# A change to a kernel

A Trainium2 kernel in raw Bass. Each change is traced through the code before it is run; then its result is given, and at the end why.

## The inputs

From the reference program:

~~~python
D_MODEL = 1024
BATCH = 1
SEQ = 1024
DEPTH = 1
GRID_W = 64
CTX_LEN = 256
D_MIX = D_MODEL
D_MLSTM = D_MIX // 2
D_CONV = D_MIX - D_MLSTM
M_HEADS = 4
V_DIM = D_MLSTM // M_HEADS
QK_DIM = V_DIM // 2
D_QK = M_HEADS * QK_DIM
N_GATES = 4 * M_HEADS
CHUNK = 128
CONV_WIDTH = 31
N_EXPERTS = 64
TOP_K = 8
D_EXPERT = D_MODEL // 4
D_SHARED = D_EXPERT
ROUTE_SCALE = 2.5
EXPERT_BLOCK = 128
EPS = 1e-6
IN_SPLITS = (D_QK, 2 * D_QK, 2 * D_QK + D_MLSTM, 2 * D_QK + 2 * D_MLSTM,
             2 * D_QK + 2 * D_MLSTM + N_GATES, 2 * D_QK + 2 * D_MLSTM + N_GATES + D_CONV)
D_IN = 2 * D_QK + 2 * D_MLSTM + N_GATES + 2 * D_CONV
CHUNK_2 = 64
LEFT_CHUNKS = 8
BAND = LEFT_CHUNKS + 1
ATTN_HEADS = 8
HEAD_DIM = 64
D_ATTN = ATTN_HEADS * HEAD_DIM
MAX_REL = 256
REL_FUTURE = CHUNK_2 - 1
N_REL = REL_FUTURE + MAX_REL + 1
D_SSM = D_MODEL // 2
SSM_GROUP = 16
SSM_GROUPS = D_SSM // SSM_GROUP
SSM_STATE = 64
STEP_MIN = 0.001
STEP_MAX = 0.1
N_BRANCH = 2
N_GROUPS = 4
TOP_K_2 = 2
def setup_inputs(seed=0):
    out = dict(first_inputs(seed))
    for name, value in second_inputs(seed + 1).items():
        if name != "x":
            out[name + "_2"] = value
    return out
def setup_inputs(seed=0):
    import zlib
    import numpy as np
    out = dict(_drawn_inputs(seed))
    spreads = {}
    factors = {'conv_ln_b': 2.819,
     'mix_norm_gain_2': 3.657,
     'b_gate_2': 8.0,
     'q_gain_2': 8.0,
     'k_gain_2': 5.985,
     'rel_bias_2': 5.44,
     'ssm_lambda_re_2': 64.0,
     'ssm_log_step_2': 18.887,
     'ssm_b_re_2': 31.728,
     'ssm_b_im_2': 24.624,
     'ssm_c_re_2': 28.848,
     'ssm_c_im_2': 24.952,
     'b_glu_2': 23.275,
     'group_bias_2': 46.705,
     'expert_bias_2': 33.413,
     'ssm_lambda_im_2': 6.289,
     'ffn_norm_gain_2': 4.721}
    for name, (base, spread) in spreads.items():
        noise = np.random.default_rng([zlib.crc32(name.encode()), seed]).standard_normal(out[name].shape)
        drawn = base * np.exp(spread * noise) if base else spread * noise
        out[name] = jnp.asarray(drawn.astype(out[name].dtype))
    for name, factor in factors.items():
        out[name] = (out[name] * factor).astype(out[name].dtype)
    return out
~~~

## The kernel

This version passes the check below. Parts that the changes do not touch are left out, as marked.

~~~python
import math
from contextlib import ExitStack
import concourse.bass as bass
from concourse import mybir
F32 = mybir.dt.float32
F32R = mybir.dt.float32r
I32 = mybir.dt.int32
ACT = mybir.ActivationFunctionType
ALU = mybir.AluOpType
AX_X = mybir.AxisListType.X
P = 128
D = 1024
# ... lines 13 to 24 left out
D_CONV = 512
C_GB = C_GA + D_CONV
KC = D_CONV // P
# ... lines 28 to 32 left out
NCOL = STEPS * 2 * H1
# ... lines 34 to 48 left out
def setup(nc, A, out):
# ... lines 50 to 52 left out
    s.psum = nc.alloc_psum_tensor("psum", [P, 8 * 512], F32)
    s.bank = [s.psum[:, i * 512:(i + 1) * 512] for i in range(8)]
# ... lines 55 to 60 left out
    s.convw = sb("convw", [P, TAPS * KC])
# ... lines 62 to 182 left out
def stage_condition(s):
    nc, A = s.nc, s.A
    with nc.sbuf_tensor("v1", [P, P], F32) as v1, nc.sbuf_tensor("v2", [18, P], F32) as v2, \
            nc.sbuf_tensor("v3", [TAPS * KC, P], F32) as v3, \
# ... lines 187 to 197 left out
        with nc.Block() as block:
# ... lines 199 to 223 left out
            def _(pe):
# ... lines 225 to 228 left out
                pe.transpose(s.bank[0][:, 256:256 + TAPS * KC], v3[:, :],
                             s.ident[0:TAPS * KC, 0:TAPS * KC]).then_inc(vecs_turned, 1)
# ... lines 231 to 277 left out
            def _(dve):
# ... lines 279 to 281 left out
                c.then(dve.tensor_copy(s.convw[:, :], s.bank[0][:, 256:256 + TAPS * KC]))
# ... lines 283 to 392 left out
def stage_project(s):
# ... lines 394 to 398 left out
    for kind, _, _ in plan:
# ... lines 400 to 404 left out
    with nc.sbuf_tensor("b_gt", [P, 2, N_GT], F32) as b_gt:
# ... lines 406 to 413 left out
        with nc.Block() as block, nc.sbuf_tensor("w_gt", [P, KD, N_GT], F32) as w_gt, \
# ... lines 415 to 471 left out
            def _(dve):
# ... lines 473 to 476 left out
                def taps(count):
                    nonlocal taps_done
                    for _ in range(min(count, TAPS * (n_sig // 2) - taps_done)):
                        m, tap = divmod(taps_done, TAPS)
                        w = s.convw[:, tap * KC + m:tap * KC + m + 1]
# ... lines 482 to 683 left out
    s.first_norm = FirstNorm(s)
def mixer_inputs(s):
    nc = s.nc
    sb = lambda name, shape: s.mixer.enter_context(nc.sbuf_tensor(name, shape, F32))
    s.first_norm.stage(s.mixer_weights.load_first)
    s.gates = sb("gates", [P, STEPS, N_GT])
    s.qkT = sb("qkT", [P, 4, T + CTX])
    s.k_tok = sb("k_tok", [P, STEPS, D_QK])
    s.v_aug = sb("v_aug", [P, STEPS, H1, DV + 1])
    s.sig_o = s.x[:, NT // 2:NT, :].rearrange("p t (a n) -> p (t a) n", a=2)
    s.upad, s.y = sb("upad", [P, ROWS, GRID + 2 * PAD]), sb("conv_y", [P, KC, T])
    s.E, s.EM, s.MX, s.EI, s.EN, s.WS, s.EA = (sb(n, [P, STEPS, 2, H1]) for n in ("E", "EM", "MX", "EI", "EN", "WS", "EA"))
    s.M = sb("M", [P, STEPS + 1, 2, H1])
    s.NMT = sb("NMT", [NCOL, P])
    s.hs = sb("hs", [P, NT * H1])
    s.second_sum = nc.dram_tensor("moe1_second", (T, D), F32, kind="Internal").ap()
    stage_project(s)
def stage_mlstm(s):
    nc = s.nc
    pairs = [(j, d, k) for j in range(STEPS) for d in range(2) for k in range(H1 // 2)]
    P0 = NC * H1
    PS = (STEPS - 1) * H1
    NV = len(pairs) - P0
    W = DV + 1
    s.h = s.x[:, 0:NT // 2, :].rearrange("p t (a n) -> p (t a) n", a=2)
    tile_of = lambda j, d: bwd_tile(j) if d else fwd_tile(j)
    finished = lambda j: [t for t in range(NT) if max(t + NC, STEPS - 1 - t) == j]
    N, INVERT, SCALE = 512, 0, 2 * KC + 4
    sqy = s.hT[:, 0:KC, :]
    s.rstd_y = s.hcT.rearrange("p k c -> p (k c)")[:, 1024:1024 + T]
    halves = [(n, m) for n in range(2) for m in range(KC)]
    piece = lambda i: s.rstd_y[:, i * P:(i + 1) * P]
    lanes = lambda i: slice(i * DK, (i + 1) * DK)
    with ExitStack() as stack:
        sb = lambda n, shape: stack.enter_context(nc.sbuf_tensor(n, shape, F32))
        neg_mask, decay, pt = sb("neg_mask", [P, 2, P]), sb("decay", [P, 2, H1, P]), sb("pt", [P, 2, 2, P])
        wv, state, inter, hsum = (sb(n, [P, 2, 2, W]) for n in ("wv", "c_state", "inter", "hsum"))
        dn, EA2 = sb("dn", [P, 2, 2, 2]), sb("EA2", [P, STEPS, 2, H1 // 2])
        of_head, of_group, group_of = sb("of_head", [NCOL, H1]), sb("of_group", [NCOL, 2 * STEPS]), sb("group_of", [NCOL, 2 * STEPS])
        NM_high, NM_low = (sb(f"NM_{n}", [NCOL, P]) for n in ("high", "low"))
        NM4 = [sb(f"NM4_{n}", [NCOL, H1, P]) for n in ("high", "low")]
        R = lambda ap: ap.bitcast(F32R)
        masks_set, maxima_set, maxima_done, masked, exp_ready = (sem(s, f"m_{x}") for x in ("masks_set", "maxima_set", "maxima_done", "masked", "exp_ready"))
        scores_done, pt_ready, wv_ready, local_done, state_moved = (sem(s, f"m_{x}") for x in ("scores_done", "pt_ready", "wv_ready", "local_done", "state_moved"))
        num_done, inter_ready, combined = (sem(s, f"m_{x}") for x in ("num_done", "inter_ready", "combined"))
        mean_done, centred, squared, var_done, var_read = (sem(s, f"y_{x}") for x in ("mean_done", "centred", "squared", "var_done", "var_read"))
        y_inv, y_root, y_done, out_done = (sem(s, f"y_{x}") for x in ("inv", "root", "done", "out_done"))
        sq = sb("m_sq", [P, P])
        zeros, zeros_set, zeros_stored = sb("zeros", [P, 512]), sem(s, "m_zeros_set"), sem(s, "m_zeros_stored")
        both = lambda first: s.psum[:, first * 512:(first + 2) * 512].rearrange("p (i n) -> p i n", i=2)
        out_banks = lambda v: 2 + 2 * (v % 2)
        with nc.Block() as block:
            @block.sync
            def _(sp):
                sp.wait_ge(zeros_set, 1)
                for i in range(2 * NT):
                    t, a = divmod(i, 2)
                    sp.dma_start(s.second_sum[t * P:(t + 1) * P, a * 512:(a + 1) * 512], zeros[:, :]).then_inc(zeros_stored, 16)
                sp.wait_ge(zeros_stored, 16 * 2 * NT)
            @block.gpsimd
            def _(pool):
                c = s.pool_c
                pool.memset(zeros[:, :], 0.0).then_inc(zeros_set, 1)
                for p, (j, d, k) in enumerate(pairs[:PS]):
                    if p == 2:
                        c.link(pool, pool.memset(neg_mask[:, :, :], 0.0))
                        pool.affine_select(out=neg_mask[:, 0, :], in_=neg_mask[:, 0, :], compare_op=ALU.is_ge, fill=NEG,
                                           base=0, pattern=[[1, P]], channel_multiplier=-1).then_inc(masks_set, 1)
                        pool.affine_select(out=neg_mask[:, 1, :], in_=neg_mask[:, 1, :], compare_op=ALU.is_ge, fill=NEG,
                                           base=0, pattern=[[-1, P]], channel_multiplier=1).then_inc(masks_set, 1)
                    if p >= 2:
                        pool.wait_ge(local_done, p - 1)
                    for i in range(2):
                        h = 2 * k + i
                        pool.tensor_scalar(wv[:, p % 2, i, :], s.v_aug[:, tile_of(j, d), h, :], s.WS[:, j, d, h:h + 1],
                                           None, ALU.mult).then_inc(wv_ready, 1)
            @block.tensor
            def _(pe):
                def maxima(g):
                    for i in range(2):
# ... lines 764 to 769 stand in the diff
                    for i in range(2):
                        last = pe.matmul(s.bank[i][:, 0:P], s.qkT[lanes(i), 2 + k, t0:t0 + P], s.qkT[lanes(i), k, t0:t0 + P],
                                         start=True, stop=True)
                    last.then_inc(scores_done, 1)
                for n, m in halves:
                    last = pe.matmul(s.bank[2 + n][:, :], s.ones[:, :], s.y[:, m, n * N:(n + 1) * N], start=(m == 0), stop=(m == KC - 1))
                    if m == KC - 1:
                        last.then_inc(mean_done, 1)
                for p, (j, d, k) in enumerate(pairs):
                    v = p - P0
                    if v in (-4, -3):
                        n = v + 4
                        for m in range(KC):
                            pe.wait_ge(squared, n * KC + m + 1)
                            last = pe.matmul(s.bank[4 + n][:, :], s.ones[:, :], sqy[:, m, n * N:(n + 1) * N], start=(m == 0), stop=(m == KC - 1))
                        last.then_inc(var_done, 1)
                    if v == 0:
                        pe.wait_ge(centred, 2 * KC)
                    if v == 1:
                        pe.wait_ge(var_read, 2)
                    if v == -1:
                        pe.wait_ge(maxima_set, 1)
                        maxima(0)
                        scores(0)
                    if v >= 0:
                        t0, bank = tile_of(j, d) * P, out_banks(v)
                        if v >= 2:
                            pe.wait_ge(combined, v - 1)
                        pe.wait_ge(state_moved, p - H1 + 1)
# ... lines 799 to 804 stand in the diff
                        for i in range(2):
                            last = pe.matmul(s.bank[bank + i][:, 0:W], pt[:, v % 2, i, :], s.v_aug[:, tile_of(j, d), 2 * k + i, :],
                                             start=True, stop=True)
                        last.then_inc(num_done, 1)
                        if v % 2 == 0 and v + 2 < NV:
                            pe.wait_ge(masked, v // 2 + 1)
                            maxima(v // 2 + 1)
                    if p < PS:
                        pe.wait_ge(wv_ready, 2 * (p + 1))
                        if p >= 1:
                            pe.wait_ge(state_moved, p)
                        for i in range(2):
                            h = 2 * k + i
                            last = pe.matmul(s.bank[7][lanes(i), 0:W], s.k_tok[:, tile_of(j, d), h * DK:(h + 1) * DK],
                                             wv[:, p % 2, i, :], start=True, stop=True)
                        last.then_inc(local_done, 1)
            @block.scalar
            def _(act):
                def exps(g):
                    j, d, _ = pairs[P0 + 2 * g]
                    act.wait_ge(masked, g + 1)
                    for h in range(H1):
                        one = decay[:, g % 2, h, :]
                        act.activation(one, one, ACT.Exp, bias=s.E[:, j, d, h:h + 1]).then_inc(exp_ready, 1)
                def square(t, h):
                    s.act_c.then(act.activation(sq[:, :], s.h[:, t, h * DV:(h + 1) * DV], ACT.Square, accum_out=s.hs[:, t * H1 + h:t * H1 + h + 1]))
                for i, (n, m) in enumerate(halves):
                    act.wait_ge(centred, i + 1)
                    act.activation(sqy[:, m, n * N:(n + 1) * N], s.y[:, m, n * N:(n + 1) * N], ACT.Square).then_inc(squared, 1)
                exps(0)
                for v in range(NV):
                    j, d, k = pairs[P0 + v]
                    if v % 2 == 1 and v + 1 < NV:
                        exps(v // 2 + 1)
                    act.wait_ge(num_done, v + 1)
                    if v >= 2:
                        act.wait_ge(combined, v - 1)
                    for i in range(2):
                        h = 2 * k + i
                        act.activation(inter[:, v % 2, i, :], s.bank[out_banks(v) + i][:, 256:256 + W], ACT.Copy,
                                       scale=s.EI[:, j, d, h:h + 1]).then_inc(inter_ready, 1)
                    ended = [(t, h) for t in finished(j - 1) for h in range(H1)]
                    r = v % H1
                    for t, h in ended[2 * r:2 * r + 2]:
                        act.wait_ge(state_moved, H1 * j)
                        s.act_c.wait(act)
                        square(t, h)
                    if v == SCALE - 2:
                        act.wait_ge(y_inv, 2 * KC)
                        act.activation(s.rstd_y, s.rstd_y, ACT.Sqrt).then_inc(y_root, 1)
                act.wait_ge(out_done, 1)
                for t in finished(STEPS - 1):
                    for h in range(H1):
                        s.act_c.wait(act)
                        square(t, h)
                s.act_c.wait(act)
            @block.vector
            def _(dve):
                c = s.dve_c
                heads = lambda i: s.EA[lanes(i), :, :, :].rearrange("p j d (k i) -> p (j d k) i", i=2)[:, :, i]
                unit = s.ident[0:NCOL, 0:NCOL]
                c.then(dve.memset(state[:, :, :, :], 0.0))
                for i in range(2):
                    c.then(dve.tensor_copy(EA2[lanes(i), :, :, :].rearrange("p j d k -> p (j d k)"), heads(i)))
                c.then(dve.tensor_reduce(of_group[:, :], unit.rearrange("p (g h) -> p g h", h=H1), AX_X, ALU.add))
                c.link(dve, dve.tensor_reduce(of_head[:, :], unit.rearrange("p (g h) -> p h g", h=H1), AX_X, ALU.add))
                c.then(dve.tensor_copy(R(group_of[:, :]), of_group[:, :]))
                c.link(dve, dve.tensor_copy(R(NM_high[:, :]), s.NMT[:, :]))
                c.link(dve, dve.tensor_tensor(R(NM_low[:, :]), s.NMT[:, :], NM_high[:, :], ALU.subtract))
                for h in range(H1):
                    for to, of in zip(NM4, (NM_high, NM_low)):
                        c.then(dve.tensor_scalar(R(to[:, h, :]), of[:, :], of_head[:, h:h + 1], None, ALU.mult))
                c.wait(dve)
                dve.sem_inc(maxima_set, 1)
                for n, m in halves:
                    if m == 0:
                        dve.wait_ge(mean_done, n + 1)
                    y = s.y[:, m, n * N:(n + 1) * N]
                    dve.scalar_tensor_tensor(y, s.bank[2 + n][:, :], -1.0 / D_CONV, y, ALU.mult, ALU.add).then_inc(centred, 1)
                def mask(g):
# ... lines 885 to 898 left out
                for p, (j, d, k) in enumerate(pairs):
# ... lines 900 to 904 left out
                    if v >= 0:
                        dve.wait_ge(inter_ready, 2 * (v + 1))
                        H, D2 = hsum[:, v % 2, :, :], dn[:, v % 2, :, :]
                        dve.tensor_tensor(H, both(out_banks(v))[:, :, 0:W], inter[:, v % 2, :, :], ALU.add).then_inc(combined, 1)
# ... lines 909 to 932 left out
                    if INVERT <= v < INVERT + 2 * KC:
                        dve.wait_ge(var_read, 2)
                        dve.reciprocal(piece(v - INVERT), piece(v - INVERT)).then_inc(y_inv, 1)
                    if SCALE <= v < SCALE + 2 * KC:
# ... lines 937 to 942 left out
                dve.wait_ge(y_done, 2 * KC)
def stage_mix(s):
# ... lines 945 to 950 left out
    with nc.Block() as block:
# ... lines 952 to 983 left out
        def _(act):
            act.wait_ge(h_inv, 1)
            act.activation(s.hs[:, :], s.hs[:, :], ACT.Sqrt).then_inc(h_root, 1)
            for u in range(NU):
                for i in (2 * u, 2 * u + 1):
                    n, m = divmod(i, KC)
# ... lines 990 to 1034 left out
    R = staticmethod(lambda ap: ap.bitcast(F32R))
# ... lines 1036 to 1073 left out
        R = self.R
# ... lines 1075 to 1155 left out
        s, R = self.s, self.R
# ... lines 1157 to 1573 left out
    R, CHUNKS = TC * K, ND // TC
# ... lines 1575 to 1577 left out
        key, blocks, before = sb("key", [P, NT, E]), sb("blocks", [P, E]), sb("before", [P, NT + 1, E])
# ... lines 1579 to 1786 left out
    R = lambda ap: ap.bitcast(F32R)
# ... lines 1788 to 2086 left out
        to, bank = self.place(i)
# ... lines 2088 to 2093 left out
        to, bank = self.place(i)
# ... lines 2095 to 2386 left out
    R = staticmethod(lambda ap: ap.bitcast(F32R))
# ... lines 2388 to 2439 left out
        s, R = self.s, self.R
# ... lines 2441 to 2508 left out
        s, R, sums = self.s, self.R, self.sums
# ... lines 2510 to 2576 left out
        s, R, sums, ssm = self.s, self.R, self.sums, self.ssm
# ... lines 2578 to 2749 left out
        s, (n, _) = self.s, self.keys(u // 2)
# ... lines 2751 to 2802 left out
        n, _ = self.keys(u // 2)
# ... lines 2804 to 2811 left out
        n, _ = self.keys(u // 2)
# ... lines 2813 to 2845 left out
        n, _ = self.keys(u // 2)
# ... lines 2847 to 2857 left out
        n, _ = self.keys(u // 2)
# ... lines 2859 to 2919 left out
    WT, TM, MG, R, SP, U, UT = (t[n] for n in ("WT", "TM", "MG", "R", "SP", "U", "UT"))
# ... lines 2921 to 3237 left out
        t["R"] = sb("ssm_R", [P, 2, 2, GG // 2, NCH])
# ... lines 3239 to 3261 left out
    R = lambda ap: ap.bitcast(F32R)
# ... lines 3263 to 3426 left out
        return self.s.bank[7 if t in range(*self.BATCHES[7]) else 6][:, t * self.NL:(t + 1) * self.NL]
# ... lines 3428 to 3568 left out
~~~

## The check

Each version is built for the chip and then run in the instruction-level simulator with its race detector on. The run must end, and the outputs must be finite and agree with the reference within bounds. A version can fail by a data race, a semaphore race, a deadlock, NaN or inf, wrong values, a read of memory that it has not written, or a refusal by the build. The simulator fills memory that was never written with NaN and refuses most reads of bytes that still belong to an earlier tile.

## Change 1, to the kernel above

~~~diff
--- before.py
+++ after.py
@@ -764,6 +764,9 @@
                         last = pe.matmul(s.bank[6].rearrange("p (h n) -> p h n", h=H1), R(group_of[:, NC * 2 + g:NC * 2 + g + 1]).to_broadcast([NCOL, P]),
                                          R(NM4[i][:, :, :]), start=(i == 0), stop=(i == 1))
                     last.then_inc(maxima_done, 1)
+                def keep_running(v):
+                    for _ in range(8 if v < 2 * KC else 4):
+                        pe.matmul(s.bank[7][:, 256:512].rearrange("p (h n) -> p h n", h=2), R(NM_high[:, :]), R(NM4[0][:, 0:2, :]), start=True, stop=True)
                 def scores(v):
                     j, d, k = pairs[P0 + v]
                     t0 = tile_of(j, d) * P
@@ -799,6 +802,7 @@
                         for i in range(2):
                             pe.matmul(s.bank[bank + i][:, 256:256 + W], s.qkT[lanes(i), k, t0:t0 + P], state[lanes(i), d, k, :],
                                       start=True, stop=True)
+                        keep_running(v)
                         pe.wait_ge(pt_ready, v + 1)
                         if v + 1 < NV:
                             scores(v + 1)
~~~

### Trace

1. Hunks.
 - Hunk 1 defines `keep_running(v)`: 8 matmuls while `v < 2 * KC`, otherwise 4. Each writes `s.bank[7][:, 256:512]` on all 128 partitions, with stationary `R(NM_high[:, :])` and moving `R(NM4[0][:, 0:2, :])`. There is no wait and no increment.
 - Hunk 2 calls it for every `v >= 0`, after the two state matmuls into `s.bank[bank + i][:, 256:256 + W]` and before `pe.wait_ge(pt_ready, v + 1)`.

2. Sizes. `SEQ` 1024 and `CTX_LEN` 256 in tiles of 128 give 8 and 2 tiles, so STEPS is 10 and NC is 2. H1 is 4 and DV is 128, so W is 129. There are 10·2·2 = 40 pairs, P0 = 8, PS = 36, NV = 32, NCOL = 80 and KC = 4.

3. Are the operands legal? Stationary is [80, 128], moving is [80, 2, 128], and output is [128, 2, 128]: 256 fp32 columns, 1 KiB inside one 2 KiB bank. Both inputs are SBUF and F32R, as in `maxima`. Shape and space checks hold.

4. Are NM_high and NM4[0] written before the first read? The vector engine writes both through `R(...)`, then runs `c.wait(dve)` and `dve.sem_inc(maxima_set, 1)`. PE passes `pe.wait_ge(maxima_set, 1)` at v = -1, before v = 0. No printed line rewrites them afterwards. NaN or an unwritten read is closed here.

5. Can `start=True` damage a sum in bank 7? The Trainium skill's PSUM page says that it clears written bits across the bank's touched quadrants, leaving the data. The local matmuls there are each `start=True, stop=True`, so no sum is open. Their columns 0:129 do not meet 256:512, and the junk values are not read by any printed line. Values survive.

6. Who else uses bank 7? PE writes `s.bank[7][lanes(i), 0:W]` and increments `local_done`. The result feeds `state`, with `state_moved` announcing consumption. GpSimd has no PSUM access, the printed scalar block has no bank 7 read, and the vector block initialises `state`. So the consumer is a vector read in left-out lines 909 to 932; its exact instruction is not visible. PE's wait on `state_moved` before overwriting the bank shows the protocol.

7. Is that read finished when `keep_running` starts? Take v = 0, p = 8.
 - In trip p = 7, PE waits `state_moved >= 7`, covering pairs 0 to 6, then writes pair 7 into bank 7, raising `local_done` to 8.
 - In trip p = 8, it waits `centred` 8, which the vector engine finishes before its pair loop, and `state_moved >= 8 - 4 + 1 = 5`, already met.
 - Two state matmuls follow, then eight writes into bank 7. Pair 7's move needs `state_moved` 8, and PE has not asked for that.

8. Does another wait imply it? At v = 0, `scores(0)` was issued at v = -1 and no `combined` wait applies. For a middle trip, v = 10, p = 18: `combined >= 9` covers v up to 8, which is pair 16; `pt_ready >= 10` from the previous trip covers v = 9's probabilities, produced before its numerator matmul and hence before pair 17's local matmul. `state_moved >= 17` was the strongest earlier wait, covering pairs 0 to 16. Pair 17's read comes after `local_done` 18, raised by the immediately preceding PE work. It stays unordered against the four matmuls.

9. Last trips. At v = 28, p = 36, pair 35's local result is outstanding and the wait is only `state_moved >= 33`. At v = 31, p = 39, the wait is `state_moved >= 36`, so that trip alone closes. The overlap recurs through v = 0 to 28.

10. Do the separate columns save it? The PSUM page states that a TensorE write and a VectorE read in the same bank and quadrant collide even at disjoint columns. The new output spans all four quadrants. Other bank sharing here follows that rule: the scalar reads of columns 256 onward wait for `num_done`, and the vector reads of 0:W wait for `inter_ready`.

11. Deadlock and semaphores: no increments were added, and the extra matmuls wait on nothing, so neither fails.

12. Forecast: bank 7 is written by PE while the vector engine may still be reading the preceding pair's local state from it, first at v = 0. The missing order is in the waits on every schedule, so a PSUM bank conflict is expected from the race detector before any value comparison.

Verdict before the run: it fails with a data race (chance of passing: 17 in 100).

### Result

The version failed with a data race.

~~~text
PsumBankConflict: PSUM bank conflict (core 0): DVE READ(psum) and the earlier PE WRITE(psum) both use PSUM bank 7, partitions 0-31, and nothing orders them: the earlier instruction is PE instruction #648 and engine DVE is only synchronized with PE instructions through #638.
Prior Instruction I-2295 :  PE Matmult out=[dt.float32@psum_set+3840:[[4096, 128], [1, 256]]] in=[dt.float32r@NM4_high_set:[[512, 80], [1, 256]], dt.float32r@NM_high_set:[[128, 80], [1, 128]]] start_tensor_calc=True stop_tensor_calc=True tile_size=(128, 128) tile_position=(0, 0) 
Current Instruction I-3259 : DVE TensorScalarPtr wait:S[m_local_done]>=8 out=[dt.float32@c_state_set+387:[[516, 128], [1, 129]]] in=[dt.float32@c_state_set+387:[[516, 128], [1, 129]], dt.float32@EA2_set+7:[[40, 128], [1, 1]], dt.float32@psum_set+3584:[[4096, 128], [1, 129]]] op0=AluOpType.mult reverse0=False op1=AluOpType.add reverse1=False apply_transpose=False is_tensor_scalar_addr=False is_scalar_tensor_tensor=True is_tensor_tensor_scan=False negate_second_output=False  update:S[m_state_moved]++1
~~~

## Trying a fix

Step 7 found it: PE #648 is the eighth `keep_running(0)` write to bank 7; DVE's read for pair 7 waits `local_done` 8, reaching only PE #638. The filler needs a bank already free: `out_banks(v)`, columns 0:256, without another wait.

~~~diff
--- before.py
+++ after.py
@@ -767,5 +767,5 @@
                 def keep_running(v):
                     for _ in range(8 if v < 2 * KC else 4):
-                        pe.matmul(s.bank[7][:, 256:512].rearrange("p (h n) -> p h n", h=2), R(NM_high[:, :]), R(NM4[0][:, 0:2, :]), start=True, stop=True)
+                        pe.matmul(s.bank[out_banks(v)][:, 0:256].rearrange("p (h n) -> p h n", h=2), R(NM_high[:, :]), R(NM4[0][:, 0:2, :]), start=True, stop=True)
                 def scores(v):
                     j, d, k = pairs[P0 + v]
~~~

The filler inherits the waits of the state matmuls: `centred` at v = 0, `var_read` at v = 1, `combined` afterwards. Readers wait for `num_done`, raised later. Columns 256:385 keep the state product, and the numerator matmul overwrites 0:129 with `start=True`. No wait is added, so no deadlock. The remaining risk is a left-out reader of banks 2 to 5 or a large filler product, both unlikely. Chance of passing: 91 in 100.

The patched version passed the check.

In the passing run the check found no reader that conflicts with the filler in `s.bank[out_banks(v)][:, 0:256]`, which is bank 2 or bank 4. The lines that could hold another reader of these banks are left out, and the patch was not run on a chip. The patch cures the fault: the filler now falls under waits that PE already makes. It adds no wait and gives up only the filler's place in bank 7, keeping count, size and position in the trip.

## Why change 1 failed

The rule is from the Trainium skill's PSUM page: accesses by different engines at the same time collide per bank and quadrant, even at disjoint columns. Before the change `pe.wait_ge(state_moved, p)` guarded every write to bank 7 after the first. The page gives error 1004 and wrong data for colliding readers, so on a chip the result would be at risk if the accesses overlap (not run).

The trace in hindsight. The forecast was right. Steps 7 and 10 decided it, and both hold.

Step 9 overreaches with "so that trip alone closes". It leaves v = 29 and 30 unaccounted for. At v = 30 PE also waits for `combined` 29, raised at pair 36, which comes after pair 35's move if that move sits in its own vector trip; those lines are left out. The failure at v = 0 does not depend on it.

Step 6 inferred the vector read; the message confirms it, with `local_done` and `state_moved` on that instruction. It does not show that the read sits in lines 909 to 932, where step 6 places it: other parts of the vector block, such as lines 900 to 904, are left out too.

To carry over. When adding a PE write to a PSUM bank, even in unused columns or with a discarded result, list every other engine's accesses to that bank and quadrant. Check that each is ordered against the new write, for instance because PE has already waited for it, or because it waits, directly or through another engine, for an increment attached to that write or to a later PE matmul.
